# A change to a kernel

A Trainium2 kernel in Tile. Each change is traced through the code before it is run; then its result is given, and at the end why.

## The inputs

From the reference program:

~~~python
D_MODEL = 1024
BATCH = 1
SEQ = 256
DEPTH = 1
N_HEADS = 16
HEAD_DIM = 64
ATTN_WIDTH = N_HEADS * HEAD_DIM
KV_LATENT = 128
IDX_HEADS = 8
IDX_DIM = 64
TOPK_MAX = 256
Q_BLOCK = 128
RNN_WIDTH = 1024
RNN_BLOCKS = 16
RNN_BLOCK_DIM = RNN_WIDTH // RNN_BLOCKS
CONV_WIDTH = 4
LRU_C = 8.0
NORM_EPS = 1e-6
SPLITS = (ATTN_WIDTH, KV_LATENT, IDX_HEADS * IDX_DIM, IDX_DIM, IDX_HEADS, ATTN_WIDTH, RNN_WIDTH, RNN_WIDTH, 2 * D_MODEL)
IN_WIDTH = sum(SPLITS)
ROPE_THETA = 500000.0
MLA_HEADS = 8
MLA_NOPE = 64
MLA_ROPE = 32
MLA_V = 64
KV_LORA = 4 * MLA_V
Q_LORA = 3 * KV_LORA
ATTN_Q_BLOCK = 128
MOBA_HEADS = 8
MOBA_HD = 64
MOBA_ROT = MOBA_HD // 4
MOBA_BLOCK = 256
MOBA_TOPK = 3
MOBA_Q_CHUNK = 32
N_GROUPS = 4
EXPERTS_PER_GROUP = 8
N_EXPERTS = N_GROUPS * EXPERTS_PER_GROUP
EXPERT_TOPK = 2
EXPERT_FF = 256
EXPERT_BLOCK = 256
IN_WIDTH_2 = sum(IN_SPLITS)
_drawn_inputs = setup_inputs
def setup_inputs(seed=0):
    out = dict(first_inputs(seed))
    for name, value in second_inputs(seed + 1).items():
        if name != "x":
            out[name + "_2"] = value
    return out
def setup_inputs(seed=0):
    import zlib
    import numpy as np
    out = dict(_drawn_inputs(seed))
    spreads = {}
    factors = {'b_merge': 8.0,
     'kv_norm_gain': 8.0,
     'idx_ln_bias': 3.736,
     'conv_b': 2.815,
     'b_rg_a': 30.679,
     'b_rg_x': 8.0,
     'attn_norm_2': 7.525,
     'q_norm_2': 8.0,
     'kv_norm_2': 6.637,
     'b_router_group_2': 64.0,
     'final_norm_2': 21.599,
     'ffn_norm_2': 8.0,
     'b_router_expert_2': 21.76}
    for name, (base, spread) in spreads.items():
        noise = np.random.default_rng([zlib.crc32(name.encode()), seed]).standard_normal(out[name].shape)
        drawn = base * np.exp(spread * noise) if base else spread * noise
        out[name] = jnp.asarray(drawn.astype(out[name].dtype))
    for name, factor in factors.items():
        out[name] = (out[name] * factor).astype(out[name].dtype)
    return out
~~~

## The kernel

This version passes the check below. Parts that the changes do not touch are left out, as marked.

~~~python
from contextlib import ExitStack
import numpy as np
import concourse.bass as bass
import concourse.tile as tile
from concourse import mybir
from concourse._compat import with_exitstack
F32 = mybir.dt.float32
F32R = mybir.dt.float32r
I32 = mybir.dt.int32
AF = mybir.ActivationFunctionType
ALU = mybir.AluOpType
AX = mybir.AxisListType
PSUM = bass.MemoryType.PSUM
P = 128
T = 256
D = 1024
EPS = 1e-6
NEG = -1e30
TAKEN = -3e38
SLOT = 32
FILL = -2e38
NBIG, NMO, NS2, SPARE, POOLDIV = 19, 4, 7, 0, 3
KW = 5
SLOPES = [2.0 ** (-0.5 * (h + 1)) for h in range(16)]
PIECES = [("A", 1600), ("qi0", 2048), ("qi1", 2048), ("xr0", 2048), ("rg", 1024)]
# ... lines 26 to 32 left out
PIECES += [(f"{_n}{i}", 2048) for _n in ("qb", "kb", "vb") for i in range(2)]
PIECES += [(_n, 2048) for _n in ("g2a0", "g2a1", "oa0", "g2a2", "g2a3", "oa1")]
PIECES += [(f"g2b{i}", 2048) for i in range(4)] + [("ob0", 2048), ("ob1", 2048)]
PIECES += [(f"w2{i}", 2048) for i in range(4)]
DENSE = [n for n, _ in PIECES]
for _q in range(9):
    if _q < 8:
        PIECES += [(f"gu{_q}_{k}", 2048) for k in range(8)]
    if _q:
        PIECES += [(f"dn{_q - 1}_{h}", 2048) for h in range(4)]
QUARTERS = [(0, T), (T, T), (2 * T, T), (3 * T, T)]
LAST = [(0, T), (T, T), (2 * T, T), (3 * T, P), (3 * T + P, P)]
COLS = dict(PIECES)
OFFS = {}
_o = 0
for _n, _c in PIECES:
    OFFS[_n] = _o
    _o += P * _c
WTOTAL = _o
V_NORM, V_BM, V_CW, V_CB, V_BA, V_BX, V_FIN = 0, 8, 24, 56, 64, 72, 80
V_GF, V_GA2, V_QN, V_KN, V_FFN, V_HS = 88, 96, 104, 110, 112, 120
NV = 128
R_KV, R_LG, R_LB, R_RB = 0, 128, 192, 256
NR = 292
C_ID, C_TRI, C_IOTA = 0, 128, 256
NCA = 288
B_CM, B_DIST, B_RA, B_RB = 0, 256, 512, 640
NCB = 704
@with_exitstack
def tile_two_blocks(ctx: ExitStack, tc: tile.TileContext, w, xT_d, vecs_d, rows_d, consa_d, consb_d, wr_d, lam_d, out_d):
    nc = tc.nc
    cst = ctx.enter_context(tc.tile_pool(name="cst", bufs=1))
    s2p = ctx.enter_context(tc.tile_pool(name="s2p", bufs=NS2))
    tiny = ctx.enter_context(tc.tile_pool(name="tiny", bufs=4))
    bigp = ctx.enter_context(tc.tile_pool(name="bigp", bufs=NBIG))
    hl_stack, right_stack = ExitStack(), ExitStack()
    hlp = [hl_stack.enter_context(tc.tile_pool(name="hlp", bufs=4)), right_stack.enter_context(tc.tile_pool(name="hl2", bufs=2, side="right"))]
    dn = right_stack.enter_context(tc.tile_pool(name="dn", bufs=1, side="right"))
    psum_stack = ExitStack()
    psp = psum_stack.enter_context(tc.tile_pool(name="psp", bufs=2, space=PSUM))
    live = [0]
    def gone(n):
        live[0] -= n
    def big(name, dt=F32, cols=2048):
        live[0] += 1
        return slot(name, dt, cols)
    def slot(name, dt=F32, cols=2048):
        return bigp.tile([P, cols], dt, tag="big", name=name)
    def big3(name, dt=F32, m=8):
        return big(name, dt).rearrange("p (m t) -> p m t", m=m)
    def s2(name, dt=F32, cols=512):
        return s2p.tile([P, cols], dt, tag="s2", name=name)
    def tn(n, name, dt=F32):
        return tiny.tile([P, n], dt, tag=f"tn{n}", name=name)
    def mmp(name):
        return psp.tile([P, 512], F32, tag="mm", name=name, bufs=3)
    def pst(name):
        return psp.tile([P, 512], F32, tag="t", name=name)
    def pso(name="po"):
        return psp.tile([P, 512], F32, tag="o", name=name, bufs=1)
    raw = {}
    order = [n for n, _ in PIECES]
    emitted = [0]
    def load(n, t, c0=0, c1=None):
        c = COLS[n]
        c1 = c1 or c
        nc.sync.dma_start(t[:, c0:c1], w[OFFS[n]:OFFS[n] + P * c].rearrange("(p c) -> p c", p=P)[:, c0:c1])
    ring = []
    extra = []
    opened = []
    def more_slots(stack, name, n, side):
        stack.close()
        pool = ctx.enter_context(tc.tile_pool(name=name, bufs=n, side=side, reuse_waits="tile"))
        extra.extend([pool] * n)
        opened.extend([pool] * n)
    def alloc(name):
        i = emitted[0] - len(DENSE)
        if i < 0:
            return slot(name)
        if len(ring) < NBIG - 1 + NMO:
            ring.append(extra.pop() if extra else bigp)
        return ring[i % (NBIG - 1 + NMO)].tile([P, 2048], F32, tag="big", name=name)
    def ensure(upto):
        while emitted[0] <= upto:
            n = order[emitted[0]]
            raw[n] = alloc("w_" + n)
            if n in ("qi0", "dn7_3"):
                load(n, raw[n], 0, 1024)
                load(n, raw[n], 1024, 2048)
            else:
                load(n, raw[n])
            emitted[0] += 1
    def piece(name):
        i = order.index(name)
        ensure(max(i + 1, min(i - 1 + NBIG - live[0] - SPARE + len(opened), len(DENSE) - 1 + NBIG - 1 + len(opened))))
        return raw[name]
    xT = big3("xT")
    vecs = cst.tile([P, NV], F32, name="vecs")
    consa = cst.tile([P, NCA], F32, name="consa")
    consb = dn.tile([P, NCB], F32, name="consb")
    rows = cst.tile([P, NR], F32, name="rows")
    raw["A"] = slot("w_A")
    emitted[0] = 1
    for i in range(4):
        nc.sync.dma_start(xT[:, 2 * i:2 * i + 2, :], xT_d[:, 2 * i:2 * i + 2, :])
        if i == 0:
            nc.sync.dma_start(vecs, vecs_d)
        load("A", raw["A"], 400 * i, 400 * i + 400)
    ident = consa[:, C_ID:C_ID + P]
    tri = consa[:, C_TRI:C_TRI + P]
    iota = consa[:, C_IOTA:C_IOTA + 32]
    cm = consb[:, B_CM:B_CM + T]
    dist = consb[:, B_DIST:B_DIST + T]
    ones = cst.tile([P, P], F32, name="ones")
    nc.vector.memset(ones, 1.0)
    nc.scalar.activation(cst.tile([P, 1], F32, name="warm"), ones[:, 0:1], AF.Exp)
    pwarm = mmp("pwarm")
    for _ in range(5):
        nc.tensor.matmul(pwarm[:, 0:P], ones, vecs[:, 0:P], start=True, stop=True)
    ropeA = consb[:, B_RA:B_RA + 128].rearrange("p (b c) -> p b c", b=2)
    ropeB = consb[:, B_RB:B_RB + 64].rearrange("p (b c) -> p b c", b=2)
    def vec(base, m):
        return vecs[:, base + m:base + m + 1]
    def rsqrt(v, n, y=None):
        if y is None:
            y = tn(n, "rs_y")
        t = tn(n, "rs_t")
        vh = tn(n, "rs_v")
        nc.vector.tensor_scalar(y.bitcast(I32), v.bitcast(I32), -0.5, float(0x5F3759DF), ALU.mult, ALU.add)
        nc.vector.tensor_scalar(vh, v, -0.5, None, ALU.mult)
        for _ in range(3):
            for i in range(n):
                nc.vector.scalar_tensor_tensor(t[:, i:i + 1], y[:, i:i + 1], vh[:, i:i + 1], y[:, i:i + 1], ALU.mult, ALU.mult)
            nc.vector.scalar_tensor_tensor(y, t, 1.5, y, ALU.add, ALU.mult)
        return y
    todo = []
    def tick(n=1):
        for _ in range(n):
            if todo:
                for f in todo.pop(0):
                    f()
    nsplit = [0]
    def split(view, nk, width, eng=None):
        hl = (hlp[1] if len(hlp) > 1 and nsplit[0] % 3 == 0 else hlp[0]).tile([P, 1024], F32R, tag="hl", name="hl")
        n = nk * width
        h, l = (hl[:, o:o + n].rearrange("p (k c) -> p k c", k=nk) for o in (0, 512))
        nsplit[0] += 1
        e = eng or (nc.gpsimd if nsplit[0] % POOLDIV == 0 else nc.vector)
        nc.scalar.activation(h, view, AF.Copy)
        e.tensor_tensor(l, view, h.bitcast(F32), ALU.subtract)
        return h, l
    def mm3(out, ah, al, bh, bl, ks, first=True, last=True):
        n = 3 * len(ks)
        i = 0
        for k in ks:
            for l_, r_ in ((ah, bh), (ah, bl)):
                nc.tensor.matmul(out, l_(k), r_(k), start=first and i == 0, stop=last and i == n - 1)
                i += 1
        for k in ks:
            nc.tensor.matmul(out, al(k), bh(k), start=first and i == 0, stop=last and i == n - 1)
            i += 1
    def at(t, off=0):
        return lambda k: t[:, off + k, :]
    def dense_fm(ps, name, rh, rl, nk=8, width=T, c0=0, late=False):
        wv = piece(name)[:, :nk * width].rearrange("p (k c) -> p k c", k=nk)
        def part(j, q):
            c = c0 + j * P
            h, l = split(wv[:, 4 * q:4 * q + 4, c:c + P], 4, P)
            return ps[:, j * T:(j + 1) * T], (lambda k: h[:, k - 4 * q, :]), (lambda k: l[:, k - 4 * q, :]), rh, rl
        if late:
            for j in range(2):
                mm3(*part(j, 0), range(4), j == 0, False)
            tick()
            parts = [part(j, 1) for j in range(2)]
            for ks in ((4, 5), (6, 7)):
                for j in range(2):
                    mm3(*parts[j], ks, False, j == 1 and ks[0] == 6)
        else:
            nq = nk // 4
            for j in range(2):
                for q in range(nq):
                    mm3(*part(j, q), range(4 * q, 4 * q + 4), q == 0, q == nq - 1)
                if j == 0:
                    tick()
    def dense_tm(pss, name, ah, al, nk=8, width=T):
        wv = piece(name)[:, :nk * width].rearrange("p (k c) -> p k c", k=nk)
        n = min(512 // width, nk)
        one = pss[0] is pss[1]
        for q in range(0, nk, n):
            h, l = split(wv[:, q:q + n, :], n, width)
            for b in range(2):
                mm3(pss[b][:, (b * T if one else 0):][:, :width],
                    lambda k: ah[:, k, b * P:(b + 1) * P], lambda k: al[:, k, b * P:(b + 1) * P],
                    lambda k: h[:, k - q, :], lambda k: l[:, k - q, :], range(q, q + n),
                    q == 0 and (b == 0 or not one), q + n == nk and (b == 1 or not one))
            if q + n == nk // 2:
                tick()
    def bcast_s(col, tag, name):
        pt = pst("pb")
        dg = s2("dg")
        for b in range(2):
            nc.vector.tensor_scalar(dg[:, b * P:(b + 1) * P], ident, col[:, b:b + 1], None, ALU.mult)
            nc.tensor.matmul(pt[:, b * P:(b + 1) * P], ones, dg[:, b * P:(b + 1) * P], start=True, stop=True)
        t = dn.tile([P, T], F32, tag=tag, name=name)
        nc.vector.tensor_copy(t, pt[:, :T])
        return t
    def token_sums(groups):
        pt = pst("pts")
        for i, sqs in enumerate(groups):
            for b in range(2):
                for n, sq in enumerate(sqs):
                    nc.tensor.matmul(pt[:, 2 * i + b:2 * i + b + 1], sq[:, b * P:(b + 1) * P], ones[:, 0:1], start=n == 0, stop=n == len(sqs) - 1)
        return pt
    def bc2(t, m):
        return t.unsqueeze(1).to_broadcast([P, m, T])
    def v3(t, m=2):
        return t[:, :m * T].rearrange("p (m t) -> p m t", m=m)
    def split_out(dst_h, dst_l, src):
        nc.scalar.activation(dst_h, src, AF.Copy)
        nc.vector.tensor_tensor(dst_l, src, dst_h.bitcast(F32), ALU.subtract)
    BLK = ((0, P), (P, 3 * P))
    def attend(q_of, k_of, mask, scales, v_of, done):
        pr = []
        pT = []
        def logits():
            pss = [psp.tile([P, 512], F32, tag="s", name="ps_s") for _ in range(2)]
            for b, (c0, c1) in enumerate(BLK):
                for hd in range(2):
                    nc.tensor.matmul(pss[hd][:, c0:c1], q_of(hd, b), k_of(hd, c1 - c0), start=True, stop=True)
            for hd in range(2):
                ps = pss[hd]
                lg = s2("lg")
                mx = tn(2, "mx")
                sm = tn(2, "sm")
                for b, (c0, c1) in enumerate(BLK):
                    nc.vector.tensor_tensor_reduce(lg[:, c0:c1], ps[:, c0:c1], mask[b], -scales[hd], 3e38, ALU.add, ALU.min, mx[:, b:b + 1])
                    nc.scalar.activation(lg[:, c0:c1], lg[:, c0:c1], AF.Exp, bias=mx[:, b:b + 1], scale=-1.0, accum_out=sm[:, b:b + 1])
                nc.vector.reciprocal(sm, sm)
                for b, (c0, c1) in enumerate(BLK):
                    nc.vector.tensor_scalar(lg[:, c0:c1], lg[:, c0:c1], sm[:, b:b + 1], None, ALU.mult)
                pr.append(lg)
        def transposes():
            for hd in range(2):
                pt = pst("pt")
                for i in range(3):
                    nc.tensor.transpose(pt[:, i * P:(i + 1) * P], pr[hd][:, i * P:(i + 1) * P], ident)
                t = s2("pT")
                nc.scalar.activation(t[:, :3 * P], pt[:, :3 * P], AF.Copy)
                pT.append(t)
        def values():
            po = pso()
            for hd in range(2):
                o = po[64 * hd:64 * hd + 64, :]
                nc.tensor.matmul(o[:, 0:T], v_of(hd, 0), pT[hd][:, 0:T], start=True, stop=False)
                nc.tensor.matmul(o[:, P:T], v_of(hd, 1), pT[hd][:, T:3 * P], start=False, stop=True)
            done(po)
        return logits, transposes, values
    def pairs(units):
        st = [[units[0][0]]]
        for m, u in enumerate(units):
            st += [[units[m + 1][0]] if m + 1 < len(units) else [], [u[1]], [u[2]]]
        return [x for x in st if x]
    xh = big3("xh", F32R)
    xl = big3("xl", F32R)
    sqf = big("sqf")
    wA = raw["A"][:, :1600].rearrange("p (k c) -> p k c", k=8)
    pA = [psp.tile([P, 512], F32, tag="s", name="pA") for _ in range(2)]
    for q in range(4):
        for k in range(2 * q, 2 * q + 2):
            nc.scalar.activation(xh[:, k, :], xT[:, k, :], AF.Copy, scale=vec(V_NORM, k))
            nc.vector.scalar_tensor_tensor(xl[:, k, :], xT[:, k, :], vec(V_NORM, k), xh[:, k, :].bitcast(F32), ALU.mult, ALU.subtract)
        h, l = split(wA[:, 2 * q:2 * q + 2, :], 2, 200, nc.vector)
        for b in range(2):
            mm3(pA[b][:, 0:200],
                lambda k: xh[:, 2 * q + k, b * P:(b + 1) * P], lambda k: xl[:, 2 * q + k, b * P:(b + 1) * P],
                lambda k: h[:, k, :], lambda k: l[:, k, :], range(2), q == 0, q == 3)
        x2k = xT[:, 2 * q:2 * q + 2, :]
        sqk = sqf[:, 512 * q:512 * q + 512]
        if q < 3:
            nc.gpsimd.tensor_tensor(v3(sqk), x2k, x2k, ALU.mult)
        else:
            nc.scalar.activation(v3(sqk), x2k, AF.Square)
        if q:
            nc.gpsimd.tensor_tensor(sqf[:, 0:512], sqf[:, 0:512], sqk, ALU.add)
    ensure(1)
    nc.sync.dma_start(consa, consa_d)
    ensure(2)
    nc.sync.dma_start(rows, rows_d.partition_broadcast(P))
    ensure(3)
    nc.sync.dma_start(consb, consb_d)
    xhk, xlk = at(xh), at(xl)
    misc = big("misc")
    qi = misc[:, 0:1024].rearrange("p (m t) -> p m t", m=4)
    ctok = misc[:, 1024:1280].rearrange("p (b c) -> p b c", b=2)
    kdup = misc[:, 1280:1536].rearrange("p (b c) -> p b c", b=2)
    cT = misc[:, 1536:1792]
    kT = misc[:, 1792:2048]
    s_tok = cst.tile([P, 2], F32, name="s_tok")
    w8 = cst.tile([P, 16], F32, name="w8")
    def input_scale():
        pt = token_sums([[sqf[:, 0:T], sqf[:, T:2 * T]]])
        v = tn(2, "v")
        nc.vector.tensor_scalar(v, pt[:, 0:2], 1.0 / D, EPS, ALU.mult, ALU.add)
        rsqrt(v, 2, s_tok)
        gone(1)
    def latent_and_key():
        zt = s2("zt")
        for b in range(2):
            nc.vector.tensor_scalar(zt[:, b * T:b * T + 200], pA[b][:, 0:200], s_tok[:, b:b + 1], None, ALU.mult)
        va = tn(4, "va")
        junk = s2("junk")
        st6 = tn(12, "st6")
        mv = tn(4, "mv")
        for b in range(2):
            nc.vector.scalar_tensor_tensor(junk[:, :P], zt[:, b * T:b * T + P], 1.0 / KV, zt[:, b * T:b * T + P], ALU.mult, ALU.mult, accum_out=va[:, b:b + 1])
            nc.vector.bn_stats(st6[:, 6 * b:6 * b + 6], zt[:, b * T + P:b * T + 192])
            nc.vector.bn_aggr(mv[:, 2 * b:2 * b + 2], st6[:, 6 * b:6 * b + 6])
        nc.vector.tensor_copy(va[:, 2:4], mv.rearrange("p (b s) -> p b s", s=2)[:, :, 1])
        nc.vector.tensor_scalar(va, va, EPS, None, ALU.add)
        ra = rsqrt(va, 4)
        for b in range(2):
            nc.vector.tensor_scalar(kdup[:, b, 0:64], zt[:, b * T + P:b * T + 192], mv[:, 2 * b:2 * b + 1], ra[:, 2 + b:3 + b], ALU.subtract, ALU.mult)
            nc.vector.tensor_tensor(kdup[:, b, 0:64], kdup[:, b, 0:64], rows[:, R_LG:R_LG + 64], ALU.mult)
            nc.vector.tensor_tensor(kdup[:, b, 0:64], kdup[:, b, 0:64], rows[:, R_LB:R_LB + 64], ALU.add)
            nc.vector.tensor_copy(kdup[:, b, 64:128], kdup[:, b, 0:64])
            nc.vector.tensor_scalar(w8[:, 8 * b:8 * b + 8], zt[:, b * T + 192:b * T + 200], 8.0 ** -0.5, None, ALU.mult)
            nc.vector.scalar_tensor_tensor(ctok[:, b, :], zt[:, b * T:b * T + P], ra[:, b:b + 1], rows[:, R_KV:R_KV + P], ALU.mult, ALU.mult)
    def ck_transpose():
        ptA = pst("ptA")
        for b in range(2):
            nc.tensor.transpose(ptA[:, b * P:(b + 1) * P], kdup[:, b, :], ident)
        for b in range(2):
            nc.tensor.transpose(ptA[:, T + b * P:T + (b + 1) * P], ctok[:, b, :], ident)
        nc.vector.tensor_copy(kT, ptA[:, 0:T])
        nc.vector.tensor_copy(cT, ptA[:, T:2 * T])
    input_scale()
    latent_and_key()
    for i in range(2):
        ps = mmp("p_qi")
        dense_fm(ps, f"qi{i}", xhk, xlk)
        if i == 0:
            s_bc = bcast_s(s_tok, "u1f", "s_bc")
        nc.vector.tensor_tensor(qi[:, 2 * i:2 * i + 2, :], v3(ps), bc2(s_bc, 2), ALU.mult)
    sc = s2("sc")
    def index_scores(m):
        pss = [psp.tile([P, 512], F32, tag="s", name="ps_i") for _ in range(2)]
        for b, (c0, c1) in enumerate(BLK):
            for hd in range(2):
                r0 = 64 * hd
                nc.tensor.matmul(pss[hd][:, c0:c1], qi[r0:r0 + 64, m, b * P:(b + 1) * P], kT[r0:r0 + 64, 0:c1 - c0], start=True, stop=True, tile_position=(r0, 0))
        for hd in range(2):
            j = 2 * m + hd
            rl = s2("rl")
            nc.scalar.activation(rl[:, :3 * P], pss[hd][:, :3 * P], AF.Relu, scale=0.125)
            for b, (c0, c1) in enumerate(BLK):
                prev = (cm[:, P:T] if b == 0 else cm) if j == 0 else sc[:, c0:c1]
                nc.vector.scalar_tensor_tensor(sc[:, c0:c1], rl[:, c0:c1], w8[:, 8 * b + j:8 * b + j + 1], prev, ALU.mult, ALU.add)
    dm = dn.tile([P, 512], F32, tag="u2", name="dm")
    wk = s2("wk")
    def pick(r):
        for b, (c0, c1) in enumerate(BLK):
            src = sc if r == 0 else wk
            m8 = tn(8, "m8")
            nc.vector.max(m8, src[:, c0:c1])
            nc.vector.match_replace(wk[:, c0:c1], m8, src[:, c0:c1], TAKEN)
        if r == 7:
            nc.vector.tensor_scalar(wk[:, :3 * P], wk[:, :3 * P], -2e30, NEG, ALU.is_gt, ALU.mult)
            nc.vector.tensor_tensor(dm[:, 0:P], wk[:, 0:P], dist[:, P:T], ALU.add)
            nc.vector.tensor_tensor(dm[:, P:3 * P], wk[:, P:3 * P], dist, ALU.add)
    kv = {}
    def head_k(i):
        if i == 0:
            kv["k"] = big3("kTs")
        uu = raw["ukuv"]
        ps = pst("p_uk")
        for j in range(2):
            m = 2 * i + j
            nc.tensor.matmul(ps[:, j * T:(j + 1) * T], uu[:, m * P:(m + 1) * P], cT, start=True, stop=True)
        for j in range(2):
            m = 2 * i + j
            nc.scalar.activation(kv["k"][:, m, :], ps[:, j * T:(j + 1) * T], AF.Copy, scale=vec(V_HS, m))
    def head_v(i):
        if i == 0:
            kv["v"] = big3("vv", m=2)
        uu = raw["ukuv"]
        for b in range(2):
            ps = pst("p_uv")
            nc.tensor.matmul(ps, cT[:, b * P:(b + 1) * P], uu[:, 1024 + 512 * i:1536 + 512 * i], start=True, stop=True)
            nc.scalar.activation(kv["v"][:, b, 512 * i:512 * i + 512], ps, AF.Copy)
        gone(2 * i)
    hb = cst.tile([P, 32], F32, name="hb")
    sp4 = cst.tile([P, 8], F32, name="sp4")
    nsp4 = cst.tile([P, 8], F32, name="nsp4")
    nc.vector.tensor_scalar(hb[:, 0:16], vecs[:, V_BM:V_BM + 16], 0.5, None, ALU.mult)
    nc.vector.tensor_scalar(hb[:, 16:32], vecs[:, V_BA:V_BA + 16], 0.5, None, ALU.mult)
    lam = cst.tile([P, 8], F32, name="lam")
    nc.sync.dma_start(lam, lam_d)
    ab = tn(8, "ab")
    nlam = tn(8, "nlam")
    nc.vector.tensor_scalar(nlam, lam, -1.0, None, ALU.mult)
    nc.vector.tensor_tensor(ab, lam, nlam, ALU.min)
    nc.scalar.activation(ab, ab, AF.Exp)
    nc.scalar.activation(ab, ab, AF.Ln, bias=1.0)
    nc.vector.scalar_tensor_tensor(sp4, nlam, 0.0, ab, ALU.max, ALU.add)
    nc.vector.tensor_scalar(nsp4, sp4, -4.0, None, ALU.mult)
    nc.vector.tensor_scalar(sp4, sp4, 4.0, None, ALU.mult)
    gfa = cst.tile([P, 8], F32, name="gfa")
    nc.vector.tensor_tensor(gfa, vecs[:, V_GF:V_GF + 8], vecs[:, V_GA2:V_GA2 + 8], ALU.mult)
    live[0] += 2
    wr = cst.tile([P, 8, 36], F32, name="wr")
    nc.sync.dma_start(wr, wr_d)
    nc.gpsimd.tensor_tensor(wr, wr, vecs[:, V_FFN:V_FFN + 8].unsqueeze(2).to_broadcast([P, 8, 36]), ALU.mult)
    rgv = raw["rg"][:, :1024].rearrange("p (m g j) -> p m g j", m=8, g=2)
    la = big3("la")
    yy = big("yy")
    yy3 = yy.rearrange("p (m t) -> p m t", m=8)
    ix = big3("ix")
    xrt = {}
    xcs = {}
    def rnn_conv(m):
        xr = xrt[m // 2][:, m % 2, :]
        xc = xcs[m] = s2("xc")
        nc.scalar.activation(xc[:, :T], xr[:, 3:259], AF.Identity, bias=vec(V_CB, m), scale=vec(V_CW, 3 * 8 + m))
        for kk in range(3):
            nc.vector.scalar_tensor_tensor(xc[:, :T], xr[:, kk:kk + T], vec(V_CW, kk * 8 + m), xc[:, :T], ALU.mult, ALU.add)
    def rnn_gate(m):
        xc = xcs[m]
        pg = pst("pg")
        for g in range(2):
            for r0 in (0, 64):
                r = slice(r0, r0 + 64)
                nc.tensor.matmul(pg[r, g * T:(g + 1) * T], rgv[r, m, g, :], xc[r, :T], start=True, stop=True)
        rt = s2("rt")
        for g in range(2):
            nc.scalar.activation(rt[:, g * T:(g + 1) * T], pg[:, g * T:(g + 1) * T], AF.Tanh, bias=hb[:, 16 + 8 * g + m:17 + 8 * g + m], scale=0.5)
        tt = s2("tt")
        nc.scalar.activation(la[:, m, :], rt[:, 0:T], AF.Exp, bias=nsp4[:, m:m + 1], scale=nsp4[:, m:m + 1])
        nc.scalar.activation(tt[:, 0:T], rt[:, 0:T], AF.Tanh, bias=sp4[:, m:m + 1], scale=sp4[:, m:m + 1])
        nc.vector.tensor_scalar(tt[:, T:2 * T], tt[:, 0:T], 1.0, None, ALU.add)
        nc.vector.reciprocal(tt[:, T:2 * T], tt[:, T:2 * T])
        nc.vector.scalar_tensor_tensor(yy3[:, m, :], tt[:, 0:T], 2.0, tt[:, T:2 * T], ALU.mult, ALU.mult)
        nc.vector.scalar_tensor_tensor(ix[:, m, :], rt[:, T:2 * T], 1.0, xc[:, :T], ALU.add, ALU.mult)
        gone(m // 7)
    def rnn_scan(m):
        if m == 0:
            nc.scalar.activation(yy, yy, AF.Sqrt, scale=1.0 / 16)
        nc.gpsimd.tensor_tensor(yy3[:, m, :], yy3[:, m, :], ix[:, m, :], ALU.mult)
        nc.vector.tensor_tensor_scan(ix[:, m, :], la[:, m, :], yy3[:, m, :], 0.0, ALU.mult, ALU.add)
        gone(2 * (m // 7))
    def L(f, *a):
        return lambda: f(*a)
    todo += [[], [], [], [ck_transpose], [], [L(index_scores, 0)], [L(index_scores, 1)], [L(index_scores, 2)], [L(index_scores, 3), L(rnn_conv, 0)]]
    for m in range(8):
        st = [[L(pick, m)], [L(rnn_gate, m)]]
        if m < 7:
            st[0].append(L(rnn_conv, m + 1))
        if m < 4:
            st[1].append(L(head_k, m))
        elif m < 6:
            st[1].append(L(head_v, m - 4))
        todo += st
    for i in range(4):
        ps = mmp("p_xr")
        dense_fm(ps, f"xr{i}", xhk, xlk)
        xr = s2("xr", cols=520).rearrange("p (m t) -> p m t", m=2)
        nc.gpsimd.memset(xr[:, :, 0:3], 0.0)
        nc.vector.tensor_tensor(xr[:, :, 3:259], v3(ps), bc2(s_bc, 2), ALU.mult)
        xrt[i] = xr
        tick()
    qT = big3("qT")
    for i in range(4):
        ps = mmp("p_q")
        dense_fm(ps, f"q{i}", xhk, xlk)
        nc.vector.tensor_tensor(qT[:, 2 * i:2 * i + 2, :], v3(ps), bc2(s_bc, 2), ALU.mult)
        tick()
    att = {}
    def attn1(m):
        def done(po):
            if m == 0:
                att["o"] = big3("oT")
            nc.scalar.activation(att["o"][:, m, :], po[:, :T], AF.Copy, scale=0.5)
            gone(3 * (m // 7))
        return attend(lambda hd, b: qT[64 * hd:64 * hd + 64, m, b * P:(b + 1) * P],
                      lambda hd, n: kv["k"][64 * hd:64 * hd + 64, m, 0:n],
                      (dm[:, 0:P], dm[:, P:3 * P]), SLOPES[2 * m:2 * m + 2],
                      lambda hd, b: kv["v"][:, b, 64 * (2 * m + hd):64 * (2 * m + hd) + 64], done)
    st = pairs([attn1(m) for m in range(8)])
    for m in range(8):
        st[m].append(L(rnn_scan, m))
    todo += st
    def merge_gate(nm, base, i, dst):
        ps = mmp("p_" + nm)
        dense_fm(ps, f"{nm}{i}", xhk, xlk)
        g = s2("g")
        nc.vector.tensor_tensor(v3(g), v3(ps), bc2(s_bc, 2), ALU.mult)
        for j in range(2):
            m = 2 * i + j
            nc.scalar.activation(dst[:, m, :], g[:, j * T:(j + 1) * T], AF.Tanh, bias=hb[:, base + m:base + m + 1], scale=0.5)
        tick()
    def gated(nm, i, other, dh, dl):
        ps = mmp("p_" + nm)
        dense_fm(ps, f"{nm}{i}", xhk, xlk)
        sl = slice(2 * i, 2 * i + 2)
        g = s2("g")
        t = s2("gt")
        nc.vector.tensor_tensor(v3(g), v3(ps), bc2(s_bc, 2), ALU.mult)
        nc.scalar.activation(t, g, AF.Tanh, scale=0.5)
        nc.gpsimd.tensor_tensor(v3(g), v3(g), other()[:, sl, :], ALU.mult)
        nc.vector.scalar_tensor_tensor(t, t, 1.0, g, ALU.add, ALU.mult)
        split_out(dh[:, sl, :], dl[:, sl, :], v3(t))
        tick()
# ... lines 544 to 582 left out
    sq1 = dn.tile([P, 512], F32, tag="u2", name="sq1")
    for i in range(4):
# ... lines 585 to 592 left out
        for j in range(2):
            m = 2 * i + j
            q = s2("q") if m else sq1
            nc.scalar.activation(q[:, 0:T], xT[:, m, :], AF.Square)
            nc.scalar.activation(q[:, T:2 * T], xT[:, m, :], AF.Square, scale=vec(V_GF, m))
# ... lines 598 to 600 left out
    s1 = cst.tile([P, 2], F32, name="s1")
    s12 = cst.tile([P, 2], F32, name="s12")
    sbc = {}
    def block2_scale():
        pt = token_sums([[sq1[:, 0:T]], [sq1[:, T:2 * T]]])
        v = tn(2, "v")
        nc.vector.tensor_scalar(v, pt[:, 0:2], 1.0 / D, EPS, ALU.mult, ALU.add)
        rsqrt(v, 2, s1)
        v2 = tn(2, "v2")
        nc.vector.tensor_tensor(v2, s1, s1, ALU.mult)
        nc.vector.scalar_tensor_tensor(v2, v2, 1.0 / D, pt[:, 2:4], ALU.mult, ALU.mult)
        nc.vector.tensor_scalar(v2, v2, EPS, None, ALU.add)
        nc.vector.tensor_tensor(s12, rsqrt(v2, 2), s1, ALU.mult)
    def block2_bcast():
        sbc["12"] = bcast_s(s12, "u1f", "s12_bc")
        sbc["1"] = bcast_s(s1, "u1e", "s1_bc")
# ... lines 617 to 619 left out
    sq2 = dn.tile([P, 2, T], F32, tag="u2", name="sq2")
    for i in range(4):
        ps = mmp("p_cq")
        dense_fm(ps, f"cq{i}" if i < 3 else "ckv", hhk, hlk, late=i == 0)
        if i == 1:
            block2_scale()
# ... lines 626 to 633 left out
        if i in (0, 3):
            nc.gpsimd.tensor_tensor(sq2[:, i // 3, :], q[:, 0:T], q[:, T:2 * T], ALU.add)
        else:
            for j in range(2):
                nc.gpsimd.tensor_tensor(sq2[:, 0, :], sq2[:, 0, :], q[:, j * T:(j + 1) * T], ALU.add)
# ... lines 639 to 641 left out
    def put_o(which, m, po):
        if m == 0:
            obo[which] = big3("o" + which, F32R)
        split_out(obo[which][:, m, :], obo[which][:, 4 + m, :], po[:, :T])
        gone((3 if which == "a" else 2) * (m // 3))
    def rope_tm(X, H, rot, tab, eng=None):
        eng = eng or nc.vector
        half = rot // 2
        t = s2("rope")[:, :H * rot].rearrange("p (h r) -> p h r", h=H)
        bc = lambda a, n: a.unsqueeze(1).to_broadcast([P, H, n])
        eng.tensor_tensor(t[:, :, 0:half], X[:, :, half:rot], bc(tab[:, rot:rot + half], half), ALU.mult)
        eng.tensor_tensor(t[:, :, half:rot], X[:, :, 0:half], bc(tab[:, rot + half:2 * rot], half), ALU.mult)
        eng.tensor_tensor(X, X, bc(tab[:, 0:rot], rot), ALU.mult)
        eng.tensor_tensor(X, X, t, ALU.add)
    krt = dn.tile([P, 2, 32], F32, name="krt")
    sqk = cst.tile([P, 4], F32, name="sqk")
# ... lines 658 to 660 left out
    krf = dn.tile([32, T], F32, tag="u1g", name="krf")
    nc.scalar.activation(krf, ps[0:32, 0:T], AF.Copy)
    def key_rope():
        pt = pst("ptk")
        for b in range(2):
            nc.tensor.transpose(pt[:, 32 * b:32 * b + 32], krf[:, b * P:(b + 1) * P], ident[0:32, 0:32])
        for b in range(2):
            nc.vector.tensor_scalar(krt[:, b, :], pt[:, 32 * b:32 * b + 32], s12[:, b:b + 1], None, ALU.mult)
            rope_tm(krt[:, b, :].unsqueeze(1), 1, 32, ropeA[:, b, :])
    def latent_scales():
        s12q = tn(2, "s12q")
        nc.vector.tensor_tensor(s12q, s12, s12, ALU.mult)
        pt = token_sums([[sq2[:, 0, :]], [sq2[:, 1, :]]])
        vq = tn(4, "vq")
        for i, dim in ((0, 768), (1, 256)):
            nc.vector.scalar_tensor_tensor(vq[:, 2 * i:2 * i + 2], s12q, 1.0 / dim, pt[:, 2 * i:2 * i + 2], ALU.mult, ALU.mult)
        nc.vector.tensor_scalar(vq, vq, EPS, None, ALU.add)
        rq = rsqrt(vq, 4)
        for i in range(2):
            nc.vector.tensor_tensor(sqk[:, 2 * i:2 * i + 2], rq[:, 2 * i:2 * i + 2], s12, ALU.mult)
# ... lines 681 to 706 left out
    def mla_rope(b):
        rope_tm(qtm[:, b, :].rearrange("p (h c) -> p h c", c=96)[:, :, 64:96], 8, 32, ropeA[:, b, :])
        nc.gpsimd.tensor_copy(ktm[:, b, :, 64:96], krt[:, b, :].unsqueeze(1).to_broadcast([P, 8, 32]))
    mla = {}
    def mla_T(i):
        if i == 0:
            mla["q"] = big3("qTm")
            mla["k"] = big3("kTm")
        for src, dst in ((qtm, mla["q"]), (ktm.rearrange("p b h c -> p b (h c)"), mla["k"])):
            pt = pst("ptm")
            for j in range(2):
                for b in range(2):
                    c = (2 * i + j) * 96
                    nc.tensor.transpose(pt[0:96, j * T + b * P:j * T + (b + 1) * P], src[:, b, c:c + 96], ident)
            nc.vector.tensor_copy(dst[0:96, 2 * i:2 * i + 2, :], v3(pt)[0:96])
        gone(2 * (i // 3))
    def attn_mla(m):
        return attend(lambda hd, b: mla["q"][0:96, 2 * m + hd, b * P:(b + 1) * P],
                      lambda hd, n: mla["k"][0:96, 2 * m + hd, 0:n],
                      cmask, [96.0 ** -0.5] * 2,
                      lambda hd, b: vm[:, b, 64 * (2 * m + hd):64 * (2 * m + hd) + 64],
                      lambda po: put_o("a", m, po))
    mla_rope(0)
# ... lines 730 to 737 left out
    for i in range(6):
        ps = mmp("p_qkv")
        dense_tm((ps, ps), f"{'qkv'[i // 2]}b{i % 2}", hh, hl_)
        for b in range(2):
            dst = qkt[:, b, i * T:(i + 1) * T] if i < 4 else vb[:, b, (i - 4) * T:(i - 3) * T]
            nc.scalar.activation(dst, ps[:, b * T:(b + 1) * T], AF.Copy, scale=s12[:, b:b + 1])
        tick()
    tok = {}
    def residual(i, b):
        if i == 0 and b == 0:
            tok["x2"] = big3("x2", m=2)
        if b == 0:
            for j in range(4):
                m = 4 * i + j
                nc.vector.scalar_tensor_tensor(xT[:, m, :], xT[:, m, :], vec(V_GF, m), sbc["1"], ALU.mult, ALU.mult)
        pt = pst("ptx")
        for j in range(4):
            nc.tensor.transpose(pt[:, j * P:(j + 1) * P], xT[:, 4 * i + j, b * P:(b + 1) * P], ident)
        nc.scalar.activation(tok["x2"][:, b, 512 * i:512 * i + 512], pt, AF.Copy)
        gone(i * b)
    def moba_rope(b):
        rope_tm(qkt[:, b, :].rearrange("p (h c) -> p h c", c=64)[:, :, 0:16], 16, 16, ropeB[:, b, :])
    def moba_T(i):
        if i == 0:
            kv["m"] = big3("qkT")
        pt = pst("ptq")
        for j in range(2):
            for b in range(2):
                c = (2 * i + j) * P
                nc.tensor.transpose(pt[:, j * T + b * P:j * T + (b + 1) * P], qkt[:, b, c:c + P], ident)
        nc.vector.tensor_copy(kv["m"][:, 2 * i:2 * i + 2, :], v3(pt))
        gone(i // 3)
    def attn_moba(m):
        return attend(lambda hd, b: kv["m"][64 * hd:64 * hd + 64, m, b * P:(b + 1) * P],
                      lambda hd, n: kv["m"][64 * hd:64 * hd + 64, 4 + m, 0:n],
                      cmask, [64.0 ** -0.5] * 2,
                      lambda hd, b: vb[:, b, 64 * (2 * m + hd):64 * (2 * m + hd) + 64],
                      lambda po: put_o("b", m, po))
    moba_rope(0)
# ... lines 777 to 780 left out
    def gate2(nm, i, dst):
        ps = mmp("p_" + nm)
        dense_fm(ps, f"{nm}{i}", hhk, hlk)
        g = s2("g")
        nc.vector.tensor_tensor(v3(g), v3(ps), bc2(sbc["12"], 2), ALU.mult)
        nc.scalar.activation(dst[:, 2 * i:2 * i + 2, :], v3(g), AF.Tanh, scale=0.5)
        tick()
    def out2(which, i, j):
        ps = mmp("p_o" + which)
        o = obo[which]
        dense_fm(ps, f"o{which}{i}", at(o), at(o, 4), 4, 512, T * j)
        return ps, slice(4 * i + 2 * j, 4 * i + 2 * j + 2)
# ... lines 793 to 811 left out
    for i in range(2):
        for j in range(2):
            ps, m = out2("b", i, j)
            mt = s2("mt")
            nc.vector.scalar_tensor_tensor(v3(mt), tgb[:, m, :], 1.0, v3(ps), ALU.add, ALU.mult)
            (nc.vector if i * j else nc.gpsimd).tensor_tensor(v3(mt), v3(mt), tga[:, m, :], ALU.add)
            split_out(m2h[:, m, :], m2l[:, m, :], v3(mt))
    gone(3)
    def rtile(n, name, dt=F32):
        return cst.tile([P, 2, n], dt, name="r_" + name)
# ... lines 822 to 827 left out
    trir = cst.tile([P, 2, P], F32R, name="trir")
    nc.gpsimd.tensor_copy(trir[:, 0, :], tri)
    nc.gpsimd.tensor_copy(trir[:, 1, :], ones)
    ssx = cst.tile([P, 2, 4], F32, name="ssx")
    s3 = cst.tile([P, 2], F32, name="s3")
    def keep_warm(pool, t):
        tag, n = ("mm", t.shape[-1]) if pool is psp else ("m", T)
        pt = pool.tile([P, 512], F32, tag=tag, name="pwarm", bufs=3)
        nc.tensor.matmul(pt[:, 0:T], ones, t if n == T else t.unsqueeze(1).to_broadcast([P, T // n, n]), start=True, stop=True)
    plg = [pso("plg"), psp.tile([P, 512], F32, tag="s", name="plg")]
    vpre = tn(2, "vpre")
    for i in range(4):
        last = i == 3
        pss = [mmp("p_w2"), psp.tile([P, 512], F32, tag="s", name="p_w2")] if last else [mmp("p_w2")] * 2
        dense_tm(pss, f"w2{i}", m2h, m2l)
        for b in range(2):
            xs = x2[:, b, i * T:(i + 1) * T]
            nc.vector.scalar_tensor_tensor(xs, pss[b][:, (0 if last else b * T):][:, :T], 0.5, xs, ALU.mult, ALU.add)
            j2 = s2("j2")
            nc.scalar.activation(j2[:, :T], xs, AF.Square, accum_out=ssx[:, b, i:i + 1])
# ... lines 848 to 856 left out
            if last:
                vx = tn(1, "vx")
                nc.vector.scalar_tensor_tensor(vx, ssx[:, b, 3:4], 1.0 / D, vpre[:, b:b + 1], ALU.mult, ALU.add)
                keep_warm(psp, x2[:, b, i * T:(i + 1) * T])
# ... lines 861 to 888 left out
    pp = pst("p_pos")
    nc.tensor.matmul(pp[:, 0:32], trir[:, 0, :], Aa[:, 0, :], start=True, stop=True)
    nc.tensor.matmul(pp[:, 32:64], trir[:, 1, :], Aa[:, 0, :], start=True, stop=False)
    nc.tensor.matmul(pp[:, 32:64], trir[:, 0, :], Aa[:, 1, :], start=False, stop=True)
    pc = pst("p_cnt")
    nc.tensor.matmul(pc[:, 0:32], trir[:, 1, :], Aa[:, 0, :], start=True, stop=False)
    nc.tensor.matmul(pc[:, 0:32], trir[:, 1, :], Aa[:, 1, :], start=False, stop=True)
    far = rtile(32, "far")
    nc.vector.tensor_scalar(far, ex[:, :, 0:32], TAKEN, 4096.0, ALU.not_equal, ALU.mult)
# ... lines 898 to 915 left out
    nri = cst.tile([P, 1], I32, name="nri")
    def rounds():
        cmx = tn(1, "cmx")
        nc.vector.tensor_reduce(cmx, pc[:, 0:32], AX.X, ALU.max)
        thr = tn(8, "thr")
        nc.vector.tensor_scalar(thr[:, 0:7], iota[:, 1:8], float(SLOT), cmx, ALU.mult, ALU.is_lt)
        nrf = tn(1, "nrf")
        nc.vector.tensor_reduce(nrf, thr[:, 0:7], AX.X, ALU.add)
        nc.vector.tensor_copy(nri, nrf)
    gain2 = [vecs[:, V_FFN + 2 * i:V_FFN + 2 * i + 2].unsqueeze(2).to_broadcast([P, 2, P]) for i in range(4)]
    def one_hot(name, q):
        G = s2(name, cols=256).rearrange("p (b e s) -> p b e s", b=2, e=4)
        for b in range(2):
            sh = [P, 4, SLOT]
            nc.vector.tensor_tensor(G[:, b], pos[:, b, 4 * q:4 * q + 4].unsqueeze(2).to_broadcast(sh), iota.unsqueeze(1).to_broadcast(sh), ALU.is_equal)
        return G
    def gather(q, psm):
        G = one_hot("G", q).rearrange("p b e s -> p b (e s)")
        xg = [s2("xe").rearrange("p (k s) -> p k s", k=4) for _ in range(2)]
        def part(i):
            px = psm.tile([P, 512], F32, tag="m", name="px", bufs=3)
            for j in range(2):
                for b in range(2):
                    k = 2 * i + j
                    nc.tensor.matmul(px[:, j * P:(j + 1) * P], x2[:, b, k * P:(k + 1) * P], G[:, b], start=b == 0, stop=b == 1)
            nc.vector.tensor_tensor(xg[i // 2][:, i % 2 * 2:i % 2 * 2 + 2, :], px[:, :T].rearrange("p (k s) -> p k s", k=2), gain2[i], ALU.mult)
        def scales():
            pn = psm.tile([P, 512], F32, tag="m", name="pn", bufs=3)
            for b in range(2):
                nc.tensor.matmul(pn[:, 0:1], G[:, b], s3[:, b:b + 1], start=b == 0, stop=b == 1)
            ss = tn(2, "ss")
            nc.vector.tensor_scalar(ss[:, 0:1], pn[:, 0:1], 0.5, None, ALU.mult)
            nc.vector.tensor_tensor(ss[:, 1:2], ss[:, 0:1], ss[:, 0:1], ALU.mult)
            return ss
        return part, scales, xg
    def spread(q, psm, Ww):
        GW = one_hot("GW", q)
        for b in range(2):
            nc.vector.tensor_tensor(GW[:, b], GW[:, b], Ww[:, b, 4 * q:4 * q + 4].unsqueeze(2).to_broadcast([P, 4, SLOT]), ALU.mult)
        pw = psm.tile([P, 512], F32, tag="m", name="pw", bufs=3)
        for b in range(2):
            nc.tensor.transpose(pw[:, b * P:(b + 1) * P], GW[:, b].rearrange("p e s -> p (e s)"), ident)
        gwT = s2("gwT")
        nc.scalar.activation(gwT[:, :T], pw[:, :T], AF.Copy, scale=2.0)
        return gwT
    def products(q, get, psm, part, scales, xg, fresh):
        pgu = psm.tile([P, 512], F32, tag="g", name="pgu", bufs=1)
        ss = None if fresh else scales()
        for k in range(8):
            if fresh and k % 2 == 0:
                part(k // 2)
            wgu = get(f"gu{q}_{k}")
            for j in range(4):
                nc.tensor.matmul(pgu[32 * j:32 * j + 32, :], xg[k // 4][:, k % 4, 32 * j:32 * j + 32], wgu[:, 512 * j:512 * j + 512], start=k == 0, stop=k == 7, tile_position=(0, 32 * j))
            if q == 7 and k >= KW and not fresh:
                keep_warm(psm, wgu[:, 0:T])
# ... lines 972 to 977 left out
    def hidden(psm, th):
        ph = psm.tile([P, 512], F32, tag="m", name="ph", bufs=3)
        for i in range(2):
            nc.tensor.transpose(ph[:, i * P:(i + 1) * P], th[:, i * P:(i + 1) * P], ident)
        hT_ = s2("hT_")
        nc.vector.tensor_copy(hT_[:, :T], ph[:, :T])
        return hT_
    def outputs(q, get, psm, hT_, gwT, add):
        def down(c, n):
            py = psm.tile([P, 512], F32, tag="m", name="py", bufs=3)
            wd = get(f"dn{q}_{c // T}")
            o = 8 * (c % T)
            for kf in range(2):
                for j in range(4):
                    nc.tensor.matmul(py[32 * j:32 * j + 32, 0:n], hT_[:, kf * P + 32 * j:kf * P + 32 * j + 32], wd[:, o:o + n], start=kf == 0, stop=kf == 1, tile_position=(0, 32 * j))
                    o += n
            ys = s2("ys")
            nc.vector.tensor_copy(ys[:, :n], py[:, :n])
            return ys
        def sums(c, n, ys):
            for b in range(2):
                add(b, c, n, gwT[:, b * P:(b + 1) * P], ys[:, :n])
        cols = LAST if q == 7 else QUARTERS
        ys = []
        for i, (c, n) in enumerate(cols):
# ... lines 1003 to 1009 left out
    def store(xg, ssf):
        vp = tn(2, "vp")
        sf = tn(2, "sf")
        nc.vector.tensor_reduce(vp, ssf[:, :, 0:4], AX.X, ALU.add)
        nc.vector.tensor_scalar(vp, vp, 1.0 / D, EPS, ALU.mult, ALU.add)
        for b in range(2):
            vf = tn(1, "vf")
            nc.vector.scalar_tensor_tensor(vf, ssf[:, b, 4:5], 1.0 / D, vp[:, b:b + 1], ALU.mult, ALU.add)
            rsqrt(vf, 1, sf[:, b:b + 1])
        for b in range(2):
            for i in range(2):
                sl = slice(512 * i, 512 * i + 512)
                if i:
                    nc.scalar.activation(xg[:, b, sl], xg[:, b, sl], AF.Copy, scale=sf[:, b:b + 1])
                else:
                    nc.vector.tensor_scalar(xg[:, b, sl], xg[:, b, sl], sf[:, b:b + 1], None, ALU.mult)
                (nc.scalar if i else nc.sync).dma_start(out_d[b * P:(b + 1) * P, sl], xg[:, b, sl])
    def add_to(pool, xo, b, c, n, lhsT, rhs):
        pa = pool.tile([P, 512], F32, tag="m", name="pa", bufs=3)
        nc.tensor.matmul(pa[:, :n], lhsT, rhs, start=True, stop=True)
        sl = slice(c, c + n)
        nc.vector.tensor_tensor(xo[:, b, sl], xo[:, b, sl], pa[:, :n], ALU.add)
    def finish(xo, xg, fin, ssf, b, c, n):
        sl = slice(c, c + n)
        j2 = s2("j2")
        i = [c for c, _ in LAST].index(c)
        if i == 4 and b:
            nc.vector.scalar_tensor_tensor(j2[:, :n], xo[:, b, sl], 1.0, xo[:, b, sl], ALU.mult, ALU.mult, accum_out=ssf[:, b, i:i + 1])
        else:
            nc.scalar.activation(j2[:, :n], xo[:, b, sl], AF.Square, accum_out=ssf[:, b, i:i + 1])
        nc.gpsimd.tensor_tensor(xg[:, b, sl], xo[:, b, sl], fin[:, sl], ALU.mult)
    def final_gain(psm):
        fin = big("fin")[:, 0:D]
        for i in range(2):
            dg = s2("dgf")
            pf = psm.tile([P, 512], F32, tag="m", name="pf", bufs=3)
            for j in range(4):
                sl = slice(j * P, (j + 1) * P)
                nc.vector.tensor_scalar(dg[:, sl], ident, vec(V_FIN, 4 * i + j), None, ALU.mult)
            nc.tensor.matmul(pf, ones, dg[:, 0:512], start=True, stop=True)
            nc.scalar.activation(fin[:, 512 * i:512 * i + 512], pf, AF.Copy)
        return fin
    ssf = cst.tile([P, 2, 5], F32, name="ssf")
    psum_stack.close()
    with tc.tile_pool(name="psm", bufs=1, space=PSUM) as psm:
        acc = []
        def add(q):
            def f(b, c, n, lhsT, rhs):
                nc.tensor.matmul(acc[0][:, b, c // 512, c % 512:c % 512 + n], lhsT, rhs, start=q == 0 and c % 512 == 0, stop=q == 6 and c % 512 == T)
            return f
        def add_last(b, c, n, lhsT, rhs):
            add_to(psm, xo, b, c, n, lhsT, rhs)
            finish(xo, xg, fin, ssf, b, c, n)
        def get(n):
            return raw[n]
        th = products(0, get, psm, *gather(0, psm), True)
        Ww = weights()
        rounds()
        gwT = spread(0, psm, Ww)
        acc.append(psm.tile([P, 2, 2, 512], F32, tag="acc", name="acc", bufs=1))
# ... lines 1070 to 1093 left out
    with tc.For_i(0, nrv, 1):
        with tc.tile_pool(name="psl", bufs=1, space=PSUM) as psl:
            nc.vector.tensor_scalar(pos, pos, -float(SLOT), None, ALU.add)
            for q in range(8):
                def get_again(n):
                    if n not in again:
                        again[n] = big("l_" + n)
                        load(n, again[n])
                    return again[n]
                def add_again(b, c, n, lhsT, rhs):
                    add_to(psl, xo, b, c, n, lhsT, rhs)
                    if q == 7:
                        finish(xo, xg, fin, ssf, b, c, n)
                again = {}
                th = products(q, get_again, psl, *gather(q, psl), True)
                outputs(q, get_again, psl, hidden(psl, th), spread(q, psl, Ww), add_again)
            store(xg, ssf)
KV = 128
def _kcols(a, k):
    return a.reshape(k, P, a.shape[1]).transpose(1, 0, 2)
# ... lines 1114 to 1133 left out
def _pack(i):
# ... lines 1135 to 1139 left out
    def blocks(name, a, n, width=T):
        for j in range(n):
            out[f"{name}{j}"] = a[:, :, j * width:(j + 1) * width]
    blocks("qi", win[:, :, 1152:1664], 2)
    blocks("xr", win[:, :, 2760:3784], 4)
    blocks("q", win[:, :, 0:1024], 4)
# ... lines 1146 to 1172 left out
    for q in range(8):
# ... lines 1174 to 1177 left out
        for h in range(4):
            s = 2 if q == 7 and h == 3 else 1
            a = wd[4 * q:4 * q + 4, :, h * T:(h + 1) * T].reshape(4, 2, P, s, T // s)
            out[f"dn{q}_{h}"] = a.transpose(2, 3, 1, 0, 4)
# ... lines 1182 to 1185 left out
    def put(base, a):
        a = a.reshape(-1, P).T
        vecs[:, base:base + a.shape[1]] = a
# ... lines 1189 to 1209 left out
def kernel(**inputs):
# ... lines 1211 to 1216 left out
    for name, a in _pack(inputs):
        a = np.ascontiguousarray(a)
        arrays[f"in_{name}_dram"] = a
        args.append(nc.dram_tensor(f"in_{name}_dram", a.shape, _mybir.dt.from_np(a.dtype), kind="ExternalInput").ap())
    args.append(nc.dram_tensor("out_0_dram", (T, D), _mybir.dt.float32, kind="ExternalOutput").ap())
    with _tile.TileContext(nc, schedule_with_timeline_sim=True) as tc:
        tile_two_blocks(tc, *args)
    r = _run(nc, [arrays], core_ids=[0])
    return r.results[0]["out_0_dram"].reshape(1, T, D)
~~~

## The check

Each version is built for the chip and then run in the instruction-level simulator with its race detector on. The run must end, and the outputs must be finite and agree with the reference within bounds. A version can fail by a data race, a semaphore race, a deadlock, NaN or inf, wrong values, a read of memory that it has not written, or a refusal by the build. The simulator fills memory that was never written with NaN and refuses most reads of bytes that still belong to an earlier tile. Tile gives a tile its slot at its first write; tiles of one tag take their slots in the order in which the code first writes them, while other ready work may be reordered; a deadlock over slots is found when the kernel is built. The race detector takes semaphore waits and drains, with what follows from them, as order. Queue order serves between TensorE's matmuls and transposes, except in the row-tile case below; on another engine it does not order a compute instruction's write after an earlier compute instruction's read, whatever the distance. It also counts as data races, when nothing orders them, two engines on one PSUM bank and 32-partition quadrant, reads included; two matmuls from different row tiles of one tiling mode into one bank and quadrant; and two Pool instructions in which different Q7 cores both read or both write the same 16 partitions, the cores being counted from each operand's start partition. A wait on an engine's compute instruction covers its earlier compute instructions. Most reads of SBUF or PSUM bytes last written under another tensor's name are refused, padding included.

## Change 1, to the kernel above

~~~diff
--- before.py
+++ after.py
@@ -160,10 +160,16 @@
         vh = tn(n, "rs_v")
         nc.vector.tensor_scalar(y.bitcast(I32), v.bitcast(I32), -0.5, float(0x5F3759DF), ALU.mult, ALU.add)
         nc.vector.tensor_scalar(vh, v, -0.5, None, ALU.mult)
-        for _ in range(3):
+        y3 = tiny.tile([P, n], F32, tag=f"y3{n}", name="rs_y3", bufs=2)
+        nc.vector.tensor_scalar(y3, y, 1.5, None, ALU.mult)
+        for step in range(2):
             for i in range(n):
                 nc.vector.scalar_tensor_tensor(t[:, i:i + 1], y[:, i:i + 1], vh[:, i:i + 1], y[:, i:i + 1], ALU.mult, ALU.mult)
-            nc.vector.scalar_tensor_tensor(y, t, 1.5, y, ALU.add, ALU.mult)
+            if step == 0:
+                nc.vector.scalar_tensor_tensor(t, t, 5.0 / 3.0, t, ALU.add, ALU.mult)
+                nc.vector.scalar_tensor_tensor(y, t, 1.25, y3, ALU.add, ALU.mult)
+            else:
+                nc.vector.scalar_tensor_tensor(y, t, 1.5, y, ALU.add, ALU.mult)
         return y
     todo = []
     def tick(n=1):
@@ -379,7 +385,7 @@
         for b, (c0, c1) in enumerate(BLK):
             for hd in range(2):
                 r0 = 64 * hd
-                nc.tensor.matmul(pss[hd][:, c0:c1], qi[r0:r0 + 64, m, b * P:(b + 1) * P], kT[r0:r0 + 64, 0:c1 - c0], start=True, stop=True, tile_position=(r0, 0))
+                nc.tensor.matmul(pss[hd][:, c0:c1], qi[r0:r0 + 64, m, b * P:(b + 1) * P], kT[r0:r0 + 64, 0:c1 - c0], start=True, stop=True)
         for hd in range(2):
             j = 2 * m + hd
             rl = s2("rl")
~~~

### Trace

1. Hunks in order.
 - Hunk 1, `rsqrt`: a new tile `y3` of shape [P, n] (pool `tiny`, tag `y3{n}`, bufs=2) is written with 1.5·y. The loop runs two steps in place of three. Step 0 adds an in-place update of `t` and writes `y` from `t` and `y3`; step 1 keeps the old update.
 - Hunk 2, `index_scores`: `tile_position=(r0, 0)` goes. The banks (tag `s`, two slots), slices and start/stop flags stay.

2. Does step 0 compute a reciprocal square root? With `vh` = -0.5v, `t` = -0.5·v·y². Let e = 1 - v·y², so t = -(1-e)/2 and e = 1+2t. The third-order correction y·(1 + e/2 + 3e²/8) expands to y·(1.875 + 2.5t + 1.5t²), which is 1.5y·(t² + (5/3)t + 1.25). The code forms `(t + 5.0 / 3.0) * t`, then `(t + 1.25) * y3` with y3 = 1.5y. At t = -0.5: t·(t+5/3) = -0.58333, plus 1.25 gives 0.66667, times 1.5y gives y. The coefficients agree.

3. Is one step of each kind accurate enough? The constant 0x5F3759DF starts within about 3.4%, so |e| is about 0.07. The fp32 conversion of the integer bit pattern moves it by at most about a hundred low bits, far below 3.4%. After step 0 the relative error is near (5/16)·0.07³, about 1.1e-4. The Newton step leaves about 1.5·(1.1e-4)², or 2e-8, below fp32 rounding of 6e-8. The old third step reached rounding level as well, so expert and top-k selection sees only last-bit differences.

4. Do the in-place operands hurt? `scalar_tensor_tensor(t, t, 5.0 / 3.0, t, ...)` reads and writes exactly the same elements. The Trainium skill warns of partial overlap under the two-port modes; here the overlap is complete, and an instruction with two tensor inputs has no second port to spare for one source. `y` is written from `t` and `y3`, neither of which aliases it.

5. Who writes `y3` before it is read? `nc.vector.tensor_scalar(y3, y, 1.5, None, ALU.mult)` covers all n columns, after `y` was filled through `y.bitcast(I32)`, the same tile. For n = 4 the inner loop fills t columns 0, 1, 2, 3 before the full-width update; n = 1 and n = 2 fill likewise. Step 1 rewrites every `t` column from the new `y`, so the polynomial left in `t` is not reused. When `y` is `s_tok`, `s1` or `sf[:, b:b + 1]`, each access stays in that slice. The read-after-write pairs on VectorE need waits, which Tile derives from the tile accesses.

6. Can the slots of `y3` stall? One call writes one `y3` and reads it last in step 0; nothing holds it afterwards. The third call with the same n waits only for the first call's step 0, which depends on nothing later. The call inside `store` in the `For_i` behaves the same.

7. Space: the printed n values 1, 2 and 4 make three tags of two 32-byte slots, 192 bytes per partition. The total cannot be formed, because several `rtile` calls are in omitted lines. This growth is small but stays a residual risk.

8. Does losing `tile_position` change the row tile? For hd = 1, the stationary `qi[64:128, m, ...]` and the moving `kT[64:128, ...]` both start at partition 64, K = 64, with output on partitions 0–127. The Trainium skill's TensorE page says the tile position must match the operands' start partitions, row from SBUF and column from PSUM, so the position is (64, 0), equal to the removed argument. For hd = 0 it is (0, 0). `attend` issues 64-row operands at 64·hd without the argument, so inference is in use there too.

9. Could different row tiles meet in one bank? `pss[0]` and `pss[1]` are separate tiles of tag `s`, one bank each. Row tile 0 writes only `pss[0]`, columns 0:128 and 128:384; row tile 64 writes only `pss[1]`. For m = 0, a middle m and m = 3, the Relu reads release each bank before its next tile. Distinct tiles close the collision question.

10. Weighing: no fault follows from the printed lines. The riskiest new access is the in-place `t` update feeding `y`; it is closed by the exact element overlap and the identity 1.5(t² + (5/3)t + 1.25). The forecast is that the version passes, with the unseen space margin as the chief doubt.

Verdict before the run: it passes the check (chance of passing: 90 in 100).

### Result

The version passed the check.

## Why change 1 passed

A near version deadlocked:

~~~text
DeadlockException: Deadlock detected!
Tile rs_t_241 (needed by I-247, InstTensorScalarPtr from kernel.py::167) is waiting for a slot of tag 'tn4' of pool 'tiny' (bufs=4); all of that tag's slots are held by mv_231, rs_v_242, rs_y3_245, rs_y_240.
If the tiles on a line above must be live at the same time, raise bufs= for their tag or give some of them another tag.
  line 1228, in kernel: with _tile.TileContext(nc, schedule_with_timeline_sim=True) as tc:
~~~

From that version to this one:

~~~diff
--- before.py
+++ after.py
@@ -161,5 +161,5 @@
         nc.vector.tensor_scalar(y.bitcast(I32), v.bitcast(I32), -0.5, float(0x5F3759DF), ALU.mult, ALU.add)
         nc.vector.tensor_scalar(vh, v, -0.5, None, ALU.mult)
-        y3 = tn(n, "rs_y3")
+        y3 = tiny.tile([P, n], F32, tag=f"y3{n}", name="rs_y3", bufs=2)
         nc.vector.tensor_scalar(y3, y, 1.5, None, ALU.mult)
         for step in range(2):
~~~

The tightest place is tag `tn4`, which has four slots (`tiny` has `bufs=4`), in `latent_and_key`. There `va` and `mv` are live when `rsqrt(va, 4)` first writes `rs_y` and then `rs_v`: four tiles. `va` is last read by the line that fills `vh`, so its slot can pass on. `mv` cannot be freed: `mv[:, 2 * b:2 * b + 1]` is read by the `kdup` line, which also needs `ra`, the result of `rsqrt`.

In the version that passed, `rs_t` takes the slot of `va`, and `mv`, `rs_y`, `rs_v`, `rs_t` fill the tag exactly. `y3` stands outside it, under `tag=f"y3{n}"`.

In the near version `y3 = tn(n, "rs_y3")` was written before `t`, so it took that slot. The message lists just these holders, `mv_231, rs_v_242, rs_y3_245, rs_y_240`, with `rs_t_241` waiting. `mv` waits for `ra`, and `ra` waits for `t`. That is a cycle, found at build, so no program existed. The rule, slots by first write and held to the last reader, is shown by the message and the code. The arithmetic is sound: `1.25`, `5.0 / 3.0` and `1.5` form the third-order step.

The trace in hindsight. The pass was reached without the deciding count. Step 6 asks only whether the slots of `y3` stall and rightly finds that nothing holds `y3` after step 0; the four slots of `tn4`, full with `mv`, `rs_y`, `rs_v` and `rs_t`, are never counted. Step 10 names the in-place `t` update as riskiest, while the near run broke over slots.

Recounted: (5/16)·0.07³ is about 1.1e-4, 1.5 times its square about 2e-8, and three tags of two 32-byte slots are 192 bytes. Step 7 left the space total open because of left-out lines; the build settles that it fits. The simulator pass also settles steps 8 and 9 for the checker; a chip run is not run.

To carry over. When a helper gains a scratch tile, count the slots of its tag at every call, including the caller's tiles of that tag that are read after the helper returns, in order of first write.
